# A change to a kernel

A Trainium2 kernel in raw Bass for eight cores. Each change is traced through the code before it is run; then its result is given, and at the end why.

## The inputs

From the reference program:

~~~python
D_MODEL = 1024
BATCH = 8
SEQ = 4096
DEPTH = 2
MEM_LEN = 256
BLOCK = 128
DIFF_HEADS = 8
DIFF_DK = 64
DIFF_DV = 2 * DIFF_DK
SWA_HEADS = 8
SWA_KV_HEADS = 2
SWA_HD = 64
WINDOW = 128
MEM_HEADS = 4
MEM_HD = 128
N_BRANCH = 3
D_FF = 2816
NEG_INF = -1e30
EPS = 1e-6
DIFF_QK_W = DIFF_HEADS * 2 * DIFF_DK
DIFF_V_W = DIFF_HEADS * DIFF_DV
SWA_Q_W = SWA_HEADS * SWA_HD
SWA_KV_W = SWA_KV_HEADS * SWA_HD
MEM_Q_W = MEM_HEADS * MEM_HD
GATE_W = N_BRANCH * D_MODEL
IN_SIZES = [DIFF_QK_W, DIFF_QK_W, DIFF_V_W, SWA_Q_W, SWA_KV_W, SWA_KV_W, MEM_Q_W, GATE_W]
IN_SPLITS = [int(v) for v in np.cumsum(IN_SIZES)[:-1]]
IN_W = int(sum(IN_SIZES))
kernel_name = "hybrid_gated_diffattn_swa_mem_macaron"
def setup_inputs(seed: int = 0) -> dict:
    key = jax.random.key(seed)
    ks = jax.random.split(key, 24)
    L, D, F = DEPTH, D_MODEL, D_FF
    def w(k, shape, fan_in):
        return jax.random.normal(k, shape, jnp.float32) * (fan_in ** -0.5)
    def gain(k, shape):
        return 1.0 + 0.01 * jax.random.normal(k, shape, jnp.float32)
    return {
        "x": jax.random.normal(ks[0], (BATCH, SEQ, D), jnp.float32),
        "mem": jax.random.normal(ks[1], (BATCH, MEM_LEN, D), jnp.float32),
        "ffn1_norm": gain(ks[2], (L, D)),
        "ffn1_wi": w(ks[3], (L, D, 2 * F), D),
        "ffn1_wo": w(ks[4], (L, F, D), F),
        "mix_norm": gain(ks[5], (L, D)),
        "w_in": w(ks[6], (L, D, IN_W), D),
        "diff_lambda": 0.1 * jax.random.normal(ks[7], (L, 4, DIFF_DK), jnp.float32),
        "diff_subnorm": gain(ks[8], (L, DIFF_DV)),
        "swa_sinks": 0.5 * jax.random.normal(ks[9], (L, SWA_HEADS), jnp.float32),
        "mem_norm": gain(ks[10], (L, D)),
        "w_mem_kv": w(ks[11], (L, D, 2 * MEM_Q_W), D),
        "w_br_diff": w(ks[12], (L, DIFF_V_W, D), DIFF_V_W),
        "w_br_swa": w(ks[13], (L, SWA_Q_W, D), SWA_Q_W),
        "w_br_mem": w(ks[14], (L, MEM_Q_W, D), MEM_Q_W),
        "w_out": w(ks[15], (L, D, D), D),
        "ffn2_norm": gain(ks[16], (L, D)),
        "ffn2_wi": w(ks[17], (L, D, 2 * F), D),
        "ffn2_wo": w(ks[18], (L, F, D), F),
        "final_norm": gain(ks[19], (D,)),
    }
~~~

## The kernel

This version passes the check below. Parts that the changes do not touch are left out, as marked.

~~~python
import math
import numpy as np
from contextlib import ExitStack
import concourse.bass as bass
import concourse.mybir as mybir
from concourse.bass_utils import run_bass_kernel_spmd
F32 = mybir.dt.float32
BF16 = mybir.dt.bfloat16
ALU = mybir.AluOpType
AF = mybir.ActivationFunctionType
D = 1024
S = 4096
# ... lines 13 to 18 left out
T = 512
NT = S // T
KC = D // 128
NJ = DFF // 128
NJP = NJ // 2
NEG = -30000.0
# ... lines 25 to 32 stand in the diff
V1W = 66
ENGS = ("pe", "act", "dve", "pool", "sp")
NDSEM = {"sp": 88, "pool": 44}
class Res:
    __slots__ = ("name", "writers", "readers", "base", "dead")
    def __init__(self, name="", base=()):
        self.name = name
        self.writers = []
        self.readers = []
        self.base = list(base)
        self.dead = False
# ... lines 44 to 48 left out
        self.dma = dma
# ... lines 50 to 52 left out
class Rec:
    def __init__(self, nc, stack):
        self.nc = nc
        self.ops = {e: [] for e in ENGS}
        self.esem = {e: stack.enter_context(nc.semaphore("s_" + e)) for e in ENGS if e != "sp"}
        self.dsem = {e: [stack.enter_context(nc.semaphore("d_%s%d" % (e, i))) for i in range(n)]
# ... lines 59 to 64 left out
    def op(self, eng, fn, reads=(), writes=(), dma=False, over=()):
        o = Op(eng, fn, dma)
        deps = {}
        def add(d, strong):
            if d is o:
                return
            k = id(d)
            if k not in deps or (strong and not deps[k][1]):
                deps[k] = (d, strong)
# ... lines 74 to 112 left out
    def plan(self):
        seen = {e: {} for e in ENGS}
        esem = set(id(s) for s in self.esem.values())
        for o in self.seq:
# ... lines 117 to 124 left out
            for k, (sem, val, d) in want.items():
                if any(x is not d and x.snap.get(k, 0) >= val for _, _, x in want.values()):
                    continue
                o.waits.append((sem, val))
            for k, (sem, val, d) in want.items():
# ... lines 130 to 134 left out
            if o.dma or o.needed:
                o.snap = {k: v for k, v in have.items() if k in esem}
            o.deps = None
    def emit(self):
# ... lines 139 to 150 left out
        with nc.Block() as block:
            def run(ename):
                def body(eng):
                    for o in self.ops[ename]:
# ... lines 155 to 159 left out
                        if o.dma:
                            ins.then_inc(o.tok[0], 16)
                        elif o.needed:
                            ins.then_inc(o.tok[0], 1)
# ... lines 164 to 172 left out
        self.res = res
        self.lo = lo
# ... lines 175 to 181 left out
        self.mir = False
        self.on_free = []
    def span(self, off, size, mir=None):
        mir = self.mir if mir is None else mir
        lo = TOT - off - size if mir else off
# ... lines 187 to 190 left out
    def alloc(self, off, size, name, mir=None):
        lo, hi = self.span(off, size, mir)
        assert lo % 4 == 0 and size % 4 == 0
        base = []
        keep = []
        for e in self.live:
            if e[0] < hi and lo < e[1]:
                assert e[3], ("in use", name, e[2].name)
                r = e[2]
                r.dead = True
                base += [(x, False) for x in r.readers] + [(w, True) for w in r.writers]
                if not r.writers:
                    base += list(r.base)
                if e[0] < lo:
                    keep.append([e[0], lo, r, True])
                if hi < e[1]:
                    keep.append([hi, e[1], r, True])
            else:
                keep.append(e)
        res = Res(name, base)
        keep.append([lo, hi, res, False])
        self.live = keep
        ap = self.big[:, lo // 2:hi // 2]
        return Buf(res, lo, hi, ap, ap.bitcast(F32))
    def free(self, *bufs):
        for b in bufs:
            for e in self.live:
                if e[2] is b.res:
                    e[3] = True
        for f in self.on_free:
            f()
class Loader:
    def __init__(self, mem):
        self.mem = mem
        self.q = []
    def add(self, off, size, fn, mir=None, ready=None):
        lo, hi = self.mem.span(off, size, mir)
        self.q.append((lo, hi, fn, ready))
    def pump(self):
        while self.q:
            lo, hi, fn, ready = self.q[0]
            if not self.mem.is_free(lo, hi) or (ready is not None and not ready()):
                return
            self.q.pop(0)
            fn()
class Ctx:
    pass
def mm_group(ps, pairs, start=True, stop=True, skip=False):
    def fn(e):
        ins = None
        n = len(pairs)
        for i, (l, r) in enumerate(pairs):
            ins = e.matmul(ps, lhsT=l, rhs=r, start=(start and i == 0), stop=(stop and i == n - 1),
                           skip_group_check=skip)
        return ins
    return fn
def build():
    nc = bass.Bass("TRN2", target_bir_lowering=False)
    stack = ExitStack()
# ... lines 250 to 252 left out
def _build(nc, stack):
    rec = Rec(nc, stack)
    g = Ctx()
    g.nc, g.rec = nc, rec
    def din(name, shape, dt=F32):
        return nc.dram_tensor(name, list(shape), dt, kind="ExternalInput").ap()
    def scr(name, shape, dt):
        return nc.dram_tensor(name, list(shape), dt, kind="Internal").ap()
# ... lines 261 to 265 left out
    g.w_mem_kv = din("w_mem_kv", [DEPTH, D, D])
    g.w_br_diff = din("w_br_diff", [DEPTH, D, D])
    g.w_br_swa = din("w_br_swa", [DEPTH, 512, D])
    g.w_br_mem = din("w_br_mem", [DEPTH, 512, D])
    g.w_out = din("w_out", [DEPTH, D, D])
    g.gains_d = din("gains", [9, D])
# ... lines 272 to 277 stand in the diff
    g.out = nc.dram_tensor("out", [S, D], F32, kind="ExternalOutput").ap()
    g.R = scr("R", [S, D], F32)
# ... lines 280 to 282 left out
    g.OS = scr("OS", [S, 512], BF16)
    g.OM = scr("OM", [S, 512], BF16)
# ... lines 285 to 293 left out
    g.r_OS = [Res("OS") for t in range(NT)]
    g.r_OM = [Res("OM") for t in range(NT)]
    g.r_W16 = {}
    def sb(name, shape, dt):
        return stack.enter_context(nc.sbuf_tensor(name, list(shape), dt))
    g.BIG = sb("BIG", [128, TOT // 2], BF16)
    g.mem = Mem(g.BIG)
    g.wl = Loader(g.mem)
    g.al = Loader(g.mem)
    g.mem.on_free = [g.wl.pump, g.al.pump]
    g.PS = stack.enter_context(nc.psum_tensor("PS", [128, 4096], F32))
    g.psum = [g.PS[:, i * 512:(i + 1) * 512] for i in range(8)]
    g.psr = [Res("ps%d" % i) for i in range(8)]
    g.W = {}
    g.rc = Res("const")
    g.cb = sb("cb", [128, NC16], BF16)
    g.r_id = Res("ident")
# ... lines 311 to 316 stand in the diff
    rec.op("dve", lambda e: e.memset(g.nhalf, -0.5), writes=[g.r_nh])
    g.qpat = sb("qpat_sb", [128, T], BF16)
    g.grow = [sb("grow%d" % i, [128, D], F32) for i in range(2)]
    g.r_grow = [Res("grow0"), Res("grow1")]
# ... lines 321 to 344 left out
    rec = g.rec
# ... lines 346 to 362 left out
        mem = g.mem
# ... lines 364 to 377 left out
        g, rec = self.g, self.g.rec
# ... lines 379 to 389 left out
OFF_FFN = {"xnT": (0, 8192), "hid": 16384, "sa": (38912, 40960), "rt": (43008, 47104, 51200), "junk": 55296,
           "xr": (57344, 59392), "wo": 61440, "wi": 106496}
def prologue(g):
    rec, mem, sm = g.rec, g.mem, g.small
    mem.mir = False
# ... lines 395 to 446 left out
    def scalars():
# ... lines 448 to 459 left out
        for l in range(DEPTH):
# ... lines 461 to 468 left out
            for i in range(2):
                rec.op("dve", lambda e, i=i, b=b: e.reduce_sum(out=sm[:, b + i:b + i + 1],
                                                               in_=lt.f32[:, i * 64:(i + 1) * 64],
                                                               axis=mybir.AxisListType.X),
# ... lines 473 to 475 left out
            rec.op("dve", lambda e, b=b, li=li: e.scalar_tensor_tensor(out=sm[:, b + 2:b + 3], in0=sm[:, b + 1:b + 2],
                                                                       scalar=-li, in1=sm[:, b:b + 1], op0=ALU.add,
                                                                       op1=ALU.subtract),
                   reads=[g.r_sm], writes=[g.r_sm])
            rec.op("act", lambda e, l=l: e.activation(out=sm[:, 40 + 8 * l:48 + 8 * l],
                                                      in_=sm[:, 40 + 8 * l:48 + 8 * l], func=AF.Exp),
# ... lines 482 to 490 stand in the diff
        mem.free(*(m0 + km + [lp, lt]))
    request_ffn(g, 0, 0, False, {3: first_rows, 7: rest})
def load_T(g, buf, src, t, r_src, nw, c0=0, nc8=8, n=T):
    assert len(r_src.writers) == nw, (r_src.name, t, len(r_src.writers), nw)
    out = buf.ap[:, c0 * n:(c0 + nc8) * n].rearrange("p (c n) -> p c n", c=nc8)
    g.rec.op("sp", lambda e: e.dma_start(out=out, in_=src, transpose=True) if t is None else
             e.dma_start(out=out, in_=src[t * T:(t + 1) * T, :], transpose=True),
             reads=[r_src], writes=[buf.res], dma=True)
def request_ffn(g, l, which, mir, between={}):
    rec, mem = g.rec, g.mem
# ... lines 501 to 537 left out
    rec = g.rec
# ... lines 539 to 559 left out
    rec, mem = g.rec, g.mem
    key = (l, which)
    first = l == 0 and which == 0
    last = l == DEPTH - 1 and which == 1
    mir = (l, which) in ((0, 1), (1, 0))
    mem.mir = mir
# ... lines 566 to 571 left out
    sa = [mem.alloc(o, 2048, "sa") for o in OFF_FFN["sa"]]
# ... lines 573 to 659 left out
    rec = g.rec
# ... lines 661 to 668 left out
O_WKD = 135168
O_MK = 139264
# ... lines 671 to 677 stand in the diff
O_MEMT = 189632
O_WMEM = (151616, 181440)
def request_mix(g, l):
    rec, mem = g.rec, g.mem
    mir = l == 1
    wv = g.w_in[l].rearrange("(c p) n -> p c n", p=128)
    wm = g.w_mem_kv[l].rearrange("(c p) n -> p c n", p=128)
    g.uT = [None] * NT
# ... lines 686 to 696 left out
        for kv in range(2):
# ... lines 698 to 717 left out
        g.uT[t] = b
# ... lines 719 to 721 left out
    for t in range(1, NT):
        g.al.add(O_UT + 8192 * (7 - t), 8192, lambda t=t: ut(t), mir,
                 ready=(lambda: len(g.r_XN[NT - 1].writers) == 4 and g.rows is None) if t == 7 else None)
    def wd(h):
        b = mem.alloc(6144 * (7 - h), 6144, "wdiff", mir)
        g.W[("wd", l, h)] = b
        v = b.ap.rearrange("p (a c n) -> p a c n", a=3, c=KC)
        for a in range(3):
# ... lines 730 to 737 stand in the diff
    mem.mir = mir
    g.al.pump()
    g.wl.pump()
# ... lines 741 to 747 stand in the diff
    QZ = [None, None]
    QM = [None, None]
# ... lines 750 to 764 stand in the diff
        return 6 + npj[0] % 2
    def Wsm(c, col, n=128):
        o = c * SM_W + col - DIFF_W
        return wsm.ap[:, o:o + n]
    def proj(t):
# ... lines 770 to 773 left out
        def q(cs):
            pi = pjbank()
            ps = g.psum[pi]
# ... lines 777 to 779 left out
            rec.op("dve", lambda e: e.tensor_scalar(out=QZ[b].ap[0:64, o:o + T], in0=ps[0:64, :], scalar1=0.125,
                                                    scalar2=None, op0=ALU.mult), reads=[g.psr[pi]], writes=[QZ[b].res])
            rec.op("act", lambda e: e.mul(out=QZ[b].ap[64:128, o + T:o + 2 * T], in_=ps[64:128, :], mul=0.125),
                   reads=[g.psr[pi]], writes=[QZ[b].res])
        def k(kv):
            pi = pjbank()
# ... lines 786 to 794 stand in the diff
            ub = g.uT[t].ap
            def mm(e):
                ins = None
                for blk in range(4):
                    for c in range(KC):
                        o = c * T + blk * 128
                        ins = e.matmul(ps[:, blk * 128:(blk + 1) * 128], lhsT=ub[:, o:o + 128], rhs=Wsm(c, 3712),
                                       start=(c == 0), stop=(c == KC - 1))
                return ins
# ... lines 804 to 807 left out
        def m(hm):
            pi = pjbank()
            ps = g.psum[pi]
            rec.op("pe", mm_group(ps, [(Wsm(c, 3840 + hm * 128), U(c)) for c in range(KC)]),
                   reads=[wsm.res, g.uT[t].res], writes=[g.psr[pi]])
            rec.op("act", lambda e: e.copy(out=QM[b].ap[:, hm * T:(hm + 1) * T], in_=ps), reads=[g.psr[pi]],
                   writes=[QM[b].res])
        for kv in range(2):
            out.append(lambda kv=kv: k(kv))
        out.append(v)
        for cs in range(4):
            out.append(lambda cs=cs: q(cs))
# ... lines 820 to 827 stand in the diff
    memT = g.memT
    for hm in range(4):
        pi = pjbank()
        ps = g.psum[pi]
        rec.op("pe", mm_group(ps[:, 0:MEM], [(WM(c, hm * 128, 128), memT.ap[:, c * MEM:(c + 1) * MEM]) for c in range(KC)]),
# ... lines 833 to 835 left out
    for mc in range(2):
        pi = pjbank()
        ps = g.psum[pi]
        rec.op("pe", mm_group(ps, [(memT.ap[:, c * MEM + mc * 128:c * MEM + (mc + 1) * 128], WM(c, 512, 512))
                                   for c in range(KC)]),
               reads=[wm[0].res, wm[1].res, memT.res], writes=[g.psr[pi]])
        rec.op("dve", lambda e, mc=mc, ps=ps: e.tensor_copy(out=mv3[:, 4 * mc:4 * mc + 4, 0:128],
                                                            in_=ps.rearrange("p (b n) -> p b n", n=128)),
# ... lines 844 to 857 stand in the diff
    def emit_qk(it, i, t):
        b = t % 2
        sb_i = i % 2
        Sb = g.psum[sb_i]
        p = P[i % 4]
        if it[0] == "s":
            _, qb, cs = it
            kv = cs // 2
            n = 4 * t + qb
# ... lines 867 to 900 stand in the diff
                                        QM[b].ap[:, hm * T:(hm + 1) * T])]),
                   reads=[mk.res, QM[b].res], writes=[g.psr[sb_i]])
            rec.op("act", lambda e: e.activation(out=p.ap, in_=Sb, func=AF.Exp, scale=128.0 ** -0.5),
                   reads=[g.psr[sb_i]], writes=[p.res])
    nob = [0]
    def emit_pv(it, i, t):
        p = P[i % 4]
        if it[0] == "s":
            _, qb, cs = it
            kv = cs // 2
            n = 4 * t + qb
            ws = (1,) if n == 0 else (0, 1)
# ... lines 913 to 942 left out
        else:
# ... lines 944 to 946 left out
            for half in range(2):
                bk = 2 + (nob[0] - 1 + half) % 4
                def pvm(e, half=half, bk=bk):
                    ins = None
                    for q2 in range(2):
                        qb = half * 2 + q2
                        ins = e.matmul(g.psum[bk][:, q2 * OR:(q2 + 1) * OR], lhsT=p.ap[:, qb * 128:(qb + 1) * 128],
# ... lines 954 to 957 left out
                if mc == 1:
                    den, r_den = denm[nden[1] % 2]
                    nden[1] += 1
                    o3 = g.psum[bk][:, 0:2 * OR].rearrange("p (h n) -> p h n", n=OR)
                    rec.op("dve", lambda e, o3=o3, den=den: e.reciprocal(out=den, in_=o3[:, :, 128]), reads=[g.psr[bk]],
                           writes=[r_den])
                    ov = omb.ap.rearrange("p (q n) -> p q n", q=4)[:, half * 2:half * 2 + 2, hm * 128:(hm + 1) * 128]
                    rec.op("dve", lambda e, o3=o3, ov=ov, den=den: e.tensor_tensor(
# ... lines 966 to 984 stand in the diff
                                                  in_=osb.ap.rearrange("p (q n) -> p q n", q=4)),
               reads=[osb.res], writes=[g.r_OS[t]], dma=True)
# ... lines 987 to 993 stand in the diff
O_PD = 170240
O_OSB = 178432
# ... lines 996 to 1001 left out
def ka_init(g, l, kb):
    rec, mem = g.rec, g.mem
    out = []
    for m in range(2):
        b = mem.alloc(O_KA + 16384 * kb + 8192 * m, 8192, "KA")
        lo = 64 * (1 - m)
        rec.op("pool", lambda e, b=b, lo=lo: e.memset(b.ap[lo:lo + 64, :], 0.0), writes=[b.res])
        rec.op("pool", lambda e, b=b, lo=lo: e.dma_start(out=b.ap[lo:lo + 3, :], in_=g.kpat_d[:, :]), writes=[b.res],
               dma=True, over=[b.res])
        out.append(b)
# ... lines 1012 to 1017 stand in the diff
    mem.mir = mir
# ... lines 1019 to 1025 stand in the diff
        rec.op("pool", lambda e, v3=v3: e.memset(v3[:, :, 128:VS], 1.0), writes=[Vh[b].res])
    Vr = [[Res("Vh", [(w, True) for w in Vh[b].res.writers]) for t in range(NT)] for b in range(2)]
    NQ = 3
    QA = [[mem.alloc(O_QA + 2048 * b + 1024 * m, 1024, "QA") for m in range(2)] for b in range(NQ)]
    for b in range(NQ):
        for m in range(2):
            lo = 64 * (1 - m)
# ... lines 1033 to 1039 left out
    rec.op("sp", lambda e: e.dma_start(out=g.dgain[:], in_=g.dsub_d[l].partition_broadcast(128)),
           writes=[g.r_dgain], dma=True)
    rec.op("dve", lambda e: e.tensor_scalar(out=g.dgain[:], in0=g.dgain[:], scalar1=1.0 - li, scalar2=None, op0=ALU.mult),
# ... lines 1043 to 1048 stand in the diff
    def O(r):
        o = (4 + r // 3) * 512 + (r % 3) * OR
        return g.PS[:, o:o + OR]
    def wd(h, a, c):
        o = a * 1024 + c * 128
        return g.W[("wd", l, h)].ap[:, o:o + 128]
    def pieces(h, t, pis=(PJ, PJ, PJ)):
        kb = h % 2
        qb = (h * NT + t) % NQ
# ... lines 1058 to 1113 stand in the diff
        for qt in range(NT):
            for kb in range(4 * (qt + 1)):
# ... lines 1116 to 1131 stand in the diff
            f()
    pre = precast_ops(g, l, 1) + (precast_ops(g, l + 1, 0) if l + 1 < DEPTH else [])
# ... lines 1134 to 1137 left out
    def pv(h, qt, kb, pb):
        hb = h % 2
        j0 = max(kb - 4 * qt, 0)
        for bk in range(3):
# ... lines 1142 to 1144 left out
            def mm(e, rs_=rs_):
                ins = None
                for r in rs_:
                    j, m = r // 2, r % 2
                    ins = e.matmul(O(r), lhsT=Pd[pb].ap[:, m * T + j * 128:m * T + (j + 1) * 128],
                                   rhs=Vh[hb].ap[:, kb * VS:kb * VS + OR], start=(kb == 0 and r % 3 == 0),
                                   stop=(kb == 4 * qt + j), skip_group_check=True)
                return ins
# ... lines 1153 to 1164 left out
    def epilogue(h, qt):
# ... lines 1166 to 1205 left out
        pending.append((nst[0] + 4, e3))
        pending.append((nst[0] + 6, lambda: e4((0, 1))))
        pending.append((nst[0] + 7, lambda: e4((2, 3))))
    nst = [0]
    queue = []
    for i, (h, qt, kb) in enumerate(steps):
# ... lines 1212 to 1217 stand in the diff
        qb = (h * NT + qt) % NQ
        dl = kb - 4 * qt
        c0 = 128 * dl if dl > 0 else 0
        def qk(e):
            ins = None
            for m in range(2):
                Sb = Sslot[sl][:, m * T:(m + 1) * T]
                ins = e.matmul(Sb[:, c0:T], lhsT=KA[hb][m].ap[:, kb * 128:(kb + 1) * 128], rhs=QA[qb][m].ap[:, c0:T],
                               start=True, stop=(dl < 0), skip_group_check=True)
                if dl >= 0:
                    ins = e.matmul(Sb[:, c0:c0 + 128], lhsT=g.identb, rhs=g.tri, start=False, stop=True,
                                   skip_group_check=True)
            return ins
        rec.op("pe", mk_qk(KA, QA, Sslot, g, hb, sl, qb, kb, dl, c0),
               reads=[KAr[hb][kb // 4], QA[qb][0].res, QA[qb][1].res, g.rc], writes=r_S[sl])
        bias = 2.0 ** (-(h + 1)) * 128.0 * dl
        rec.op("act", lambda e, pb=pb, c0=c0, bias=bias, sl=sl: e.activation(
            out=Pd[pb].ap.rearrange("p (m n) -> p m n", m=2)[:, :, c0:T],
            in_=Sslot[sl].rearrange("p (m n) -> p m n", m=2)[:, :, c0:T], func=AF.Exp, bias=bias),
# ... lines 1237 to 1244 stand in the diff
        if len(queue) > LAG:
            pv(*queue.pop(0))
    while queue:
        nst[0] += 1
        pv(*queue.pop(0))
# ... lines 1250 to 1253 left out
    for kb in range(2):
# ... lines 1255 to 1263 left out
def mk_qk(KA, QA, Sslot, g, hb, sl, qb, kb, dl, c0):
    def qk(e):
        ins = None
        for m in range(2):
            Sb = Sslot[sl][:, m * T:(m + 1) * T]
            ins = e.matmul(Sb[:, c0:T], lhsT=KA[hb][m].ap[:, kb * 128:(kb + 1) * 128], rhs=QA[qb][m].ap[:, c0:T],
                           start=True, stop=(dl < 0), skip_group_check=True)
            if dl >= 0:
                ins = e.matmul(Sb[:, c0:c0 + 128], lhsT=g.identb, rhs=g.tri, start=False, stop=True,
# ... lines 1273 to 1283 stand in the diff
OFF_M2 = {"rt": (165888, 169984, 174080, 184320), "junk": 178176, "xr": (180224, 182272)}
def request_merge(g, l):
    rec, mem = g.rec, g.mem
    mir = l == 1
# ... lines 1288 to 1296 left out
    def br(oc):
        b = mem.alloc(O_BR[oc], 4096, "br", mir)
        g.W[("br", l, oc)] = b
        v = b.ap.rearrange("p (k n) -> p k n", n=128)
        for k0, nk, src in ((0, 8, g.w_br_diff), (8, 4, g.w_br_swa), (12, 4, g.w_br_mem)):
            sv = src[l].rearrange("(k p) n -> p k n", p=128)
            rec.op("pool", lambda e, k0=k0, nk=nk, sv=sv: e.dma_start(out=v[:, k0:k0 + nk, :],
                                                                      in_=sv[:, :, oc * 128:(oc + 1) * 128]),
                   writes=[b.res], dma=True)
    def wo():
        b = mem.alloc(O_M2WO, 16384, "m2wo", mir)
        g.W[("m2wo", l)] = b
        sv = g.w_out[l].rearrange("(k p) n -> p k n", p=128)
        for k0 in (0, 4):
            rec.op("pool", lambda e, k0=k0: e.dma_start(
                out=b.ap.rearrange("p (k n) -> p k n", k=8)[:, k0:k0 + 4, :], in_=sv[:, k0:k0 + 4, :]),
# ... lines 1313 to 1324 stand in the diff
        g.mu[0] = mem.alloc(O_U[0], 8192, "mu", mir)
        load_T(g, g.mu[0], g.XN, 0, g.r_XN[0], 4)
    def od0():
        g.mod[0] = mem.alloc(O_ODT[0], 8192, "mod", mir)
        load_T(g, g.mod[0], g.OD, 0, g.r_OD[0], 8 * (l + 1) if False else 8)
# ... lines 1330 to 1335 stand in the diff
    mem.mir = mir
    g.al.pump()
# ... lines 1338 to 1348 stand in the diff
    rows = Rows(g, OFF_M2, 4)
    mg = [mem.alloc(O_MG + 1024 * k, 1024, "mg") for k in range(8)]
# ... lines 1351 to 1358 left out
        for br in range(3):
# ... lines 1360 to 1371 left out
        for br, k0, nk, src, o in ((0, 0, 8, mod[b], 0), (1, 8, 4, mos[b], 0), (2, 12, 4, mos[b], 4)):
# ... lines 1373 to 1375 left out
        for br in range(3):
# ... lines 1377 to 1384 left out
    for t in range(NT):
        b = t % 2
        lastt = t == NT - 1
        if t + 1 < NT:
# ... lines 1389 to 1395 stand in the diff
            branches(t, oc, sgs)
            if lastt:
                mem.free(g.W[("br", l, oc)], g.W[("wg", l, oc)])
            if oc + 1 < KC:
                sgs = gates(t, oc + 1)
            elif t + 1 < NT:
# ... lines 1402 to 1407 stand in the diff
            mem.mir = mir
            load_T(g, g.xn[0], g.XN, 0, g.r_XN[0], 4)
# ... lines 1410 to 1429 left out
    mem.free(*([mu[1], mod[1], mos[1], wob] + mg + sg + mm_ + rows.bufs()))
    g.rows = None
def make_consts():
    c = np.zeros((128, NC16), np.float32)
    j = np.arange(128)[:, None].astype(np.float64)
# ... lines 1435 to 1451 stand in the diff
    shared = {
        "ffn1_wi": f(inp["ffn1_wi"]), "ffn2_wi": f(inp["ffn2_wi"]),
# ... lines 1454 to 1457 left out
        "gains": np.stack([n1[0], mx[0], n2[0], n1[1], mx[1], n2[1], f(inp["final_norm"]), mn[0], mn[1]]),
        "dsub": f(inp["diff_subnorm"]),
# ... lines 1460 to 1466 stand in the diff
        m["x"] = f(inp["x"][b])
        m["mem"] = f(inp["mem"][b])
        maps.append(m)
# ... lines 1470 to 1472 left out
    res = run_bass_kernel_spmd(nc, make_in_maps(inp), core_ids=list(range(NB)))
    return np.stack([np.asarray(r["out"]) for r in res.results], axis=0).astype(np.float32)
~~~

## The check

Each version is built for the chip and then run in the instruction-level simulator with its race detector on. The run must end, and the outputs must be finite and agree with the reference within bounds. A version can fail by a data race, a semaphore race, a deadlock, NaN or inf, wrong values, a read of memory that it has not written, or a refusal by the build. The simulator fills memory that was never written with NaN and refuses most reads of bytes that still belong to an earlier tile.

## Change 1, to the kernel above

~~~diff
--- before.py
+++ after.py
@@ -25,8 +25,9 @@
 DIFF_W = 3072
 WIN_A = 4352
 SM_W = WIN_A - DIFF_W
-C_IDENT, C_TRI, C_SWAMB = 0, 128, 256
-NC16 = 2304
+C_IDENT, C_TRI, C_SWM = 0, 128, 256
+NC16 = 768
+BIGP = 3.0e38
 TOT = 196608
 VS = 130
 OR = 129
@@ -272,6 +273,8 @@
     g.cf32_d = din("cf32", [128, NC16])
     g.qpat_d = din("qpat", [3, T])
     g.kpat_d = din("kpat", [3, S])
+    g.qs_d = din("qs", [2, 5, 8, T])
+    g.kss_d = din("kss", [2, 5, 2, T])
     g.dsub_d = din("dsub", [DEPTH, 128])
     g.dlam_d = din("diff_lambda", [DEPTH, 256])
     g.sinks_d = din("swa_sinks", [DEPTH, 8])
@@ -311,6 +314,7 @@
     rec.op("pool", lambda e: e.dma_start(out=g.cb[:, 0:128], in_=g.cf32_d[:, 0:128]), writes=[g.r_id], dma=True)
     g.identb = g.cb[:, C_IDENT:C_IDENT + 128]
     g.tri = g.cb[:, C_TRI:C_TRI + 128]
+    g.swm = g.cb[:, C_SWM:C_SWM + 512]
     g.small = sb("small", [128, 64], F32)
     g.nhalf = g.small[:, 60:64]
     g.r_nh = Res("nhalf")
@@ -482,9 +486,8 @@
                    reads=[g.r_sm], writes=[g.r_sm])
     def rest():
         scalars()
-        for f, w in ((128, 1024), (1152, NC16 - 1152)):
-            rec.op("pool", lambda e, f=f, w=w: e.dma_start(out=g.cb[:, f:f + w], in_=g.cf32_d[:, f:f + w]),
-                   reads=[g.r_id], writes=[g.rc], dma=True)
+        rec.op("pool", lambda e: e.dma_start(out=g.cb[:, 128:NC16], in_=g.cf32_d[:, 128:NC16]), reads=[g.r_id],
+               writes=[g.rc], dma=True)
         for lo in (0, 64):
             rec.op("pool", lambda e, lo=lo: e.dma_start(out=g.qpat[lo:lo + 3, :], in_=g.qpat_d[:, :]), writes=[g.rc],
                    dma=True)
@@ -671,7 +674,7 @@
 O_MV = 141312
 O_QZ = 143424
 O_QM = 159808
-O_KD = 168000
+O_KD = (168000, 0, 4096, 8192)
 O_V1 = 174144
 O_P = 177344
 O_OSM = 181440
@@ -730,8 +733,9 @@
             c0 = a * 1024 + h * 128
             rec.op("pool", lambda e, a=a, c0=c0: e.dma_start(out=v[:, a, :, :], in_=wv[:, :, c0:c0 + 128]),
                    writes=[b.res], dma=True)
+    g.swa_t = 0
     for h in range(8):
-        g.wl.add(6144 * (7 - h), 6144, lambda h=h: wd(h), mir)
+        g.wl.add(6144 * (7 - h), 6144, lambda h=h: wd(h), mir, ready=lambda h=h: g.swa_t >= min(h + 2, 6))
 def swa_mem(g, l):
     rec, mem, sm = g.rec, g.mem, g.small
     mir = l == 1
@@ -741,7 +745,14 @@
     wsm, wkd = g.W[("wsm", l)], g.W[("wkd", l)]
     esink = sm[:, 40 + 8 * l:48 + 8 * l]
     P = [mem.alloc(O_P + 1024 * i, 1024, "P") for i in range(4)]
-    KD = [mem.alloc(O_KD + 2048 * i, 2048, "KD") for i in range(3)]
+    KD = [[mem.alloc(o + 2048 * e, 2048, "KD") for e in range(2)] for o in O_KD]
+    def kd_init(i):
+        for hh in range(2):
+            b, lo = KD[i][hh], 64 * (1 - hh)
+            rec.op("dve", lambda e, b=b, lo=lo: e.memset(b.ap[lo:lo + 64, :], 0.0), writes=[b.res])
+            rec.op("pool", lambda e, b=b, lo=lo, i=i: e.dma_start(
+                out=b.ap[lo:lo + 5, :].rearrange("p (k n) -> p k n", k=2), in_=g.kss_d[i % 2]), writes=[b.res], dma=True,
+                over=[b.res])
     V1 = [mem.alloc(O_V1 + 1056 * i, 1056, "V1") for i in range(3)]
     mk = mem.alloc(O_MK, 2048, "mk")
     mv = mem.alloc(O_MV, 2080, "mv")
@@ -750,15 +761,25 @@
     def qalloc(b):
         QZ[b] = mem.alloc(O_QZ + 8192 * b, 8192, "QZ")
         QM[b] = mem.alloc(O_QM + 4096 * b, 4096, "QM")
+    def qinit(b):
         q4 = QZ[b].ap.rearrange("p (c e n) -> p c e n", c=4, e=2)
         rec.op("dve", lambda e: e.memset(q4[64:128, :, 0, :], 0.0), writes=[QZ[b].res])
         rec.op("dve", lambda e: e.memset(q4[0:64, :, 1, :], 0.0), writes=[QZ[b].res])
+        for e2 in range(2):
+            lo = 64 * (1 - e2)
+            rec.op("pool", lambda e, e2=e2, lo=lo: e.dma_start(
+                out=q4[lo:lo + 5, :, e2, :], in_=g.qs_d[b].rearrange("r (c e) n -> r c e n", e=2)[:, :, e2, :]),
+                writes=[QZ[b].res], dma=True, over=[QZ[b].res])
     qalloc(0)
-    for i in range(3):
-        v3 = V1[i].ap.rearrange("p (b n) -> p b n", n=V1W)
-        rec.op("dve", lambda e, v3=v3: e.memset(v3[:, :, 64:66], 1.0), writes=[V1[i].res])
     mv3 = mv.ap.rearrange("p (b n) -> p b n", n=VS)
-    rec.op("dve", lambda e: e.memset(mv3[:, :, 128:130], 1.0), writes=[mv.res])
+    def inits():
+        kd_init(0)
+        qinit(0)
+        for i in range(3):
+            v3 = V1[i].ap.rearrange("p (b n) -> p b n", n=V1W)
+            rec.op("dve", lambda e, v3=v3: e.memset(v3[:, :, 64:66], 1.0), writes=[V1[i].res])
+        rec.op("dve", lambda e: e.memset(mv3[:, :, 128:130], 1.0), writes=[mv.res])
+        kd_init(1)
     npj = [0]
     def pjbank():
         npj[0] += 1
@@ -786,9 +807,11 @@
             ps = g.psum[pi]
             rec.op("pe", mm_group(ps, [(wkd.ap[:, c * 256 + kv * 128:c * 256 + (kv + 1) * 128], U(c)) for c in range(KC)]),
                    reads=[wkd.res, g.uT[t].res], writes=[g.psr[pi]])
-            kd = KD[t % 3]
-            rec.op("dve", lambda e: e.tensor_copy(out=kd.ap[:, kv * T:(kv + 1) * T], in_=ps), reads=[g.psr[pi]],
-                   writes=[kd.res])
+            for hh in range(2):
+                kd, lo = KD[t % 4][hh], 64 * hh
+                rec.op("dve", lambda e, kd=kd, lo=lo: e.tensor_copy(out=kd.ap[lo:lo + 64, kv * T:(kv + 1) * T],
+                                                                    in_=ps[lo:lo + 64, :]),
+                       reads=[g.psr[pi]], writes=[kd.res])
         def v():
             pi = pjbank()
             ps = g.psum[pi]
@@ -820,8 +843,10 @@
         for hm in range(4):
             out.append(lambda hm=hm: m(hm))
         return out
-    for f in proj(0):
+    for i, f in enumerate(proj(0)):
         f()
+        if i == 4:
+            inits()
     wm = [g.W[("wmem", l, 0)], g.W[("wmem", l, 1)]]
     def WM(c, o, n):
         return wm[c // 4].ap[:, (c % 4) * D + o:(c % 4) * D + o + n]
@@ -844,14 +869,17 @@
                reads=[g.psr[pi]], writes=[mv.res])
     mem.free(wm[0], wm[1], memT)
     qalloc(1)
+    qinit(1)
+    kd_init(2)
+    kd_init(3)
     osb = mem.alloc(O_OSM, 4096, "osb")
     omb = mem.alloc(O_OSM + 4096, 4096, "omb")
     dens = [(sm[:, 32 + 4 * i:36 + 4 * i], Res("den")) for i in range(2)]
     denm = [(sm[:, 8 + 2 * i:10 + 2 * i], Res("denm")) for i in range(2)]
     nden = [0, 0]
     nit = [0]
-    def kblk(kv, n):
-        return KD[(n // 4) % 3].ap[:, kv * T + (n % 4) * 128:kv * T + (n % 4 + 1) * 128]
+    def kblk(kv, n, hh):
+        return KD[(n // 4) % 4][hh].ap[:, kv * T + (n % 4) * 128:kv * T + (n % 4 + 1) * 128]
     def vblk(kv, n):
         o = ((n % 4) * 2 + kv) * V1W
         return V1[(n // 4) % 3].ap[:, o:o + 65]
@@ -867,34 +895,23 @@
             ws = (1,) if n == 0 else (0, 1)
             def qk(e):
                 ins = None
-                first = True
                 for hh in range(2):
                     for w in ws:
                         o = cs * 1024 + hh * T + qb * 128
-                        ins = e.matmul(Sb[:, hh * 256 + w * 128:hh * 256 + (w + 1) * 128], lhsT=kblk(kv, n - 1 + w),
-                                       rhs=QZ[b].ap[:, o:o + 128], start=first, stop=False, skip_group_check=True)
-                        first = False
-                mb = C_SWAMB + 2 * cs * 256
-                if n == 0:
-                    for hh in range(2):
-                        ins = e.matmul(Sb[:, hh * 256 + 128:hh * 256 + 256], lhsT=g.identb,
-                                       rhs=g.cb[:, mb + hh * 256 + 128:mb + hh * 256 + 256], start=False, stop=(hh == 1),
-                                       skip_group_check=True)
-                else:
-                    ins = e.matmul(Sb, lhsT=g.identb, rhs=g.cb[:, mb:mb + 512], start=False, stop=True,
-                                   skip_group_check=True)
+                        ins = e.matmul(Sb[:, hh * 256 + w * 128:hh * 256 + (w + 1) * 128], lhsT=kblk(kv, n - 1 + w, hh),
+                                       rhs=QZ[b].ap[:, o:o + 128], start=(hh == 0 and w == ws[0]),
+                                       stop=(hh == 1 and w == 1), skip_group_check=True)
                 return ins
-            rd = [QZ[b].res, KD[(n // 4) % 3].res, g.rc]
+            rd = [QZ[b].res] + [x.res for x in KD[(n // 4) % 4]]
             if n > 0:
-                rd.append(KD[((n - 1) // 4) % 3].res)
+                rd += [x.res for x in KD[((n - 1) // 4) % 4]]
             rec.op("pe", qk, reads=rd, writes=[g.psr[sb_i]])
+            pa, sa, ma = p.ap, Sb, g.swm
             if n == 0:
-                rec.op("act", lambda e: e.activation(out=p.ap.rearrange("p (a b) -> p a b", a=2)[:, :, 128:256],
-                                                     in_=Sb.rearrange("p (a b) -> p a b", a=2)[:, :, 128:256],
-                                                     func=AF.Exp), reads=[g.psr[sb_i]], writes=[p.res])
-            else:
-                rec.op("act", lambda e: e.activation(out=p.ap, in_=Sb, func=AF.Exp), reads=[g.psr[sb_i]],
-                       writes=[p.res])
+                pa, sa, ma = [x.rearrange("p (a b) -> p a b", a=2)[:, :, 128:256] for x in (pa, sa, ma)]
+            rec.op("act", lambda e: e.activation(out=pa, in_=sa, func=AF.Exp), reads=[g.psr[sb_i]], writes=[p.res])
+            rec.op("dve", lambda e: e.tensor_tensor(out=pa, in0=pa, in1=ma, op=ALU.min), reads=[p.res, g.rc],
+                   writes=[p.res])
         else:
             _, hm, mc = it
             rec.op("pe", mm_group(Sb, [(mk.ap[:, hm * MEM + mc * 128:hm * MEM + (mc + 1) * 128],
@@ -966,19 +983,24 @@
                         out=ov, in0=o3[:, :, 0:128], in1=den.unsqueeze(2).to_broadcast([128, 2, 128]),
                         op=ALU.mult), reads=[g.psr[bk], r_den], writes=[omb.res])
     for t in range(NT):
+        g.swa_t = t
+        g.wl.pump()
         items = [("s", qb, cs) for qb in range(4) for cs in range(4)] + [("m", hm, mc) for hm in range(4) for mc in range(2)]
         fill = proj(t + 1) if t + 1 < NT else []
         nf = len(fill)
         if t == NT - 1:
             mem.free(wsm, wkd)
             att_begin(g, l)
+            fill = [lambda t2=t2: first_keys(g, l, t2, pjbank()) for t2 in range(NT)]
+            nf = NT
         for i, it in enumerate(items):
             emit_qk(it, nit[0] + i, t)
             while fill and (nf - len(fill)) * 22 <= i * nf:
                 fill.pop(0)()
-            if i >= 1:
-                emit_pv(items[i - 1], nit[0] + i - 1, t)
-        emit_pv(items[-1], nit[0] + len(items) - 1, t)
+            if i >= 2:
+                emit_pv(items[i - 2], nit[0] + i - 2, t)
+        for i in (len(items) - 2, len(items) - 1):
+            emit_pv(items[i], nit[0] + i, t)
         nit[0] += len(items)
         r0 = t * T
         rec.op("sp", lambda e, r0=r0: e.dma_start(out=g.OS[r0:r0 + T, :].rearrange("(q p) n -> p q n", p=128),
@@ -987,7 +1009,7 @@
         rec.op("sp", lambda e, r0=r0: e.dma_start(out=g.OM[r0:r0 + T, :].rearrange("(q p) n -> p q n", p=128),
                                                   in_=omb.ap.rearrange("p (q n) -> p q n", q=4)),
                reads=[omb.res], writes=[g.r_OM[t]], dma=True)
-    mem.free(*(P + KD + V1 + QZ + QM + [mk, mv, osb, omb]))
+    mem.free(*(P + [x for k in KD for x in k] + V1 + QZ + QM + [mk, mv, osb, omb]))
 O_KA = 114688
 O_VH = 147456
 O_QA = 164096
@@ -1012,6 +1034,18 @@
     return out
 def att_begin(g, l):
     g.KA = [ka_init(g, l, 0), None]
+    g.KAr = [ka_res(g.KA[0]), None]
+def ka_res(ka):
+    return [Res("KA", [(w, True) for m in range(2) for w in ka[m].res.writers]) for t in range(NT)]
+def first_keys(g, l, t, pi):
+    rec = g.rec
+    w, u, ps = g.W[("wd", l, 0)], g.uT[t], g.psum[pi]
+    rec.op("pe", mm_group(ps, [(w.ap[:, 1024 + c * 128:1024 + (c + 1) * 128], u.ap[:, c * T:(c + 1) * T])
+                               for c in range(KC)]), reads=[w.res, u.res], writes=[g.psr[pi]])
+    for m in range(2):
+        rec.op("dve", lambda e, m=m, ka=g.KA[0][m]: e.tensor_copy(
+            out=ka.ap[64 * m:64 * m + 64, t * T:(t + 1) * T], in_=ps[64 * m:64 * m + 64, :]),
+            reads=[g.psr[pi]], writes=[g.KAr[0][t]])
 def diff_attention(g, l):
     rec, mem, sm = g.rec, g.mem, g.small
     mir = l == 1
@@ -1019,7 +1053,8 @@
     li = 0.8 - 0.6 * math.exp(-0.3 * l)
     g.KA[1] = ka_init(g, l, 1)
     KA = g.KA
-    KAr = [[Res("KA", [(w, True) for m in range(2) for w in KA[kb][m].res.writers]) for t in range(NT)] for kb in range(2)]
+    g.KAr[1] = ka_res(KA[1])
+    KAr = g.KAr
     Vh = [mem.alloc(O_VH + 8320 * b, 8320, "Vh") for b in range(2)]
     for b in range(2):
         v3 = Vh[b].ap.rearrange("p (k n) -> p k n", n=VS)
@@ -1043,6 +1078,7 @@
            reads=[g.r_dgain], writes=[g.r_dgain])
     lam = sm[:, l * 4 + 2:l * 4 + 3]
     PJ = 7
+    NPC = 5
     qhead = [None] * NQ
     Sslot = [g.PS[:, 0:1024], g.PS[:, 1024:2048]]
     r_S = [[g.psr[0], g.psr[1]], [g.psr[2], g.psr[3]]]
@@ -1058,56 +1094,55 @@
         u = g.uT[t]
         w = g.W[("wd", l, h)]
         out = []
-        def kq(a, p):
+        def unit(a, mms, drain, skip):
             pi = pis[a]
-            ps = g.psum[pi]
-            rec.op("pe", mm_group(ps, [(wd(h, a, c), u.ap[:, c * T:(c + 1) * T]) for c in (2 * p, 2 * p + 1)],
-                                  start=(p == 0), stop=(p == 3)), reads=[w.res, u.res], writes=[g.psr[pi]])
-            if p < 3:
-                return
-            if a == 1:
+            cut = [round(len(mms) * i / NPC + 0.001) for i in range(NPC + 1)]
+            def piece(i):
+                part = mms[cut[i]:cut[i + 1]]
+                def mm(e):
+                    ins = None
+                    for o, l, r, st, sp in part:
+                        ins = e.matmul(g.psum[pi][:, o:o + r.shape[-1]], lhsT=l, rhs=r, start=st, stop=sp,
+                                       skip_group_check=skip)
+                    return ins
+                rec.op("pe", mm, reads=[w.res, u.res], writes=[g.psr[pi]])
+                if i == NPC - 1:
+                    drain(g.psum[pi], pi)
+            return [lambda i=i: piece(i) for i in range(NPC)]
+        def k_out(ps, pi):
+            for m in range(2):
+                rec.op("dve", lambda e, m=m: e.tensor_copy(
+                    out=KA[kb][m].ap[64 * m:64 * m + 64, t * T:(t + 1) * T], in_=ps[64 * m:64 * m + 64, :]),
+                    reads=[g.psr[pi]], writes=[KAr[kb][t]])
+        def q_out(ps, pi):
+            if qhead[qb] != h:
+                qhead[qb] = h
                 for m in range(2):
-                    rec.op("dve", lambda e, m=m: e.tensor_copy(
-                        out=KA[kb][m].ap[64 * m:64 * m + 64, t * T:(t + 1) * T], in_=ps[64 * m:64 * m + 64, :]),
-                        reads=[g.psr[pi]], writes=[KAr[kb][t]])
-            else:
-                if qhead[qb] != h:
-                    qhead[qb] = h
-                    for m in range(2):
-                        lo = 64 * (1 - m)
-                        rec.op("dve", lambda e, m=m, lo=lo: e.tensor_scalar(
-                            out=QA[qb][m].ap[lo:lo + 3, :], in0=g.qpat[lo:lo + 3, :], scalar1=2.0 ** (-(h + 1)),
-                            scalar2=None, op0=ALU.mult), reads=[g.rc], writes=[QA[qb][m].res], over=[QA[qb][m].res])
-                for m in range(2):
-                    rec.op("dve", lambda e, m=m: e.tensor_scalar(out=QA[qb][m].ap[64 * m:64 * m + 64, :],
-                                                                 in0=ps[64 * m:64 * m + 64, :], scalar1=0.125,
-                                                                 scalar2=None, op0=ALU.mult),
-                           reads=[g.psr[pi]], writes=[QA[qb][m].res])
-                if h == 7:
-                    mem.free(u)
-                if t == 7:
-                    mem.free(w)
-        def vp(p):
-            pi = pis[2]
-            ps = g.psum[pi]
-            blk = p
-            def mm(e):
-                ins = None
-                for c in range(KC):
-                    ins = e.matmul(ps[:, blk * 128:(blk + 1) * 128], lhsT=u.ap[:, c * T + blk * 128:c * T + (blk + 1) * 128],
-                                   rhs=wd(h, 2, c), start=(c == 0), stop=(c == KC - 1), skip_group_check=True)
-                return ins
-            rec.op("pe", mm, reads=[w.res, u.res], writes=[g.psr[pi]])
-            if p == 3:
-                dst = Vh[kb].ap.rearrange("p (k n) -> p k n", n=VS)[:, 4 * t:4 * t + 4, 0:128]
-                rec.op("dve", lambda e: e.tensor_copy(out=dst, in_=ps.rearrange("p (k n) -> p k n", n=128)),
-                       reads=[g.psr[pi]], writes=[Vr[kb][t]])
-        for p in range(4):
-            out.append(lambda p=p: kq(1, p))
-        for p in range(4):
-            out.append(lambda p=p: vp(p))
-        for p in range(4):
-            out.append(lambda p=p: kq(0, p))
+                    lo = 64 * (1 - m)
+                    rec.op("dve", lambda e, m=m, lo=lo: e.tensor_scalar(
+                        out=QA[qb][m].ap[lo:lo + 3, :], in0=g.qpat[lo:lo + 3, :], scalar1=2.0 ** (-(h + 1)),
+                        scalar2=None, op0=ALU.mult), reads=[g.rc], writes=[QA[qb][m].res], over=[QA[qb][m].res])
+            for m in range(2):
+                rec.op("dve", lambda e, m=m: e.tensor_scalar(out=QA[qb][m].ap[64 * m:64 * m + 64, :],
+                                                             in0=ps[64 * m:64 * m + 64, :], scalar1=0.125,
+                                                             scalar2=None, op0=ALU.mult),
+                       reads=[g.psr[pi]], writes=[QA[qb][m].res])
+            if h == 7:
+                mem.free(u)
+            if t == 7:
+                mem.free(w)
+        def v_out(ps, pi):
+            dst = Vh[kb].ap.rearrange("p (k n) -> p k n", n=VS)[:, 4 * t:4 * t + 4, 0:128]
+            rec.op("dve", lambda e: e.tensor_copy(out=dst, in_=ps.rearrange("p (k n) -> p k n", n=128)),
+                   reads=[g.psr[pi]], writes=[Vr[kb][t]])
+        def kq_mm(a):
+            return [(0, wd(h, a, c), u.ap[:, c * T:(c + 1) * T], c == 0, c == KC - 1) for c in range(KC)]
+        v_mm = [(b * 128, u.ap[:, c * T + b * 128:c * T + (b + 1) * 128], wd(h, 2, c), c == 0, c == KC - 1)
+                for b in range(4) for c in range(KC)]
+        if h > 0:
+            out += unit(1, kq_mm(1), k_out, False)
+        out += unit(2, v_mm, v_out, True)
+        out += unit(0, kq_mm(0), q_out, False)
         return out
     steps = []
     for h in range(8):
@@ -1116,16 +1151,18 @@
                 steps.append((h, qt, kb))
     HS = 144
     LEAD = 50
+    idle = [0]
     fill = []
     for h in range(8):
         for t in range(NT):
             due = h * HS + 2 * t * (t + 1)
             for i, f in enumerate(pieces(h, t)) if not (h == 0 and t < 3) else ():
-                plan = min(h * HS - LEAD + (t * 12 + i) * HS / 96.0, due - 14 + i)
-                if i >= 8:
+                un, k = i // NPC + (h == 0), i % NPC
+                plan = h * HS - LEAD + (t * 3 + un) * (NPC + 1) + k
+                if un == 2:
                     hp, tp = (h, t - NQ) if t >= NQ else (h - 1, t - NQ + NT)
                     plan = max(plan, hp * HS + 2 * (tp + 1) * (tp + 2))
-                fill.append((plan, due, h, t, f))
+                fill.append((plan, due, k, t, f))
     n0 = 0
     for t in range(3):
         for f in pieces(0, t, ((3 * t) % 4, (3 * t + 1) % 4, (3 * t + 2) % 4)):
@@ -1212,6 +1249,7 @@
         nst[0] = i
         while fill and fill[0][1] <= i:
             fill.pop(0)[4]()
+            idle[0] = i + 1
         hb = h % 2
         sl = i % 2
         pb = i % NPD
@@ -1237,8 +1275,11 @@
             reads=r_S[sl], writes=[Pd[pb].res])
         while pending and pending[0][0] <= i:
             pending.pop(0)[1]()
-        if fill and fill[0][0] <= i:
-            fill.pop(0)[4]()
+        if fill and fill[0][0] <= i and (fill[0][2] > 0 or idle[0] <= i):
+            f = fill.pop(0)
+            f[4]()
+            if f[2] == NPC - 1:
+                idle[0] = i + 2
         if pre and (npre - len(pre)) * (6 * HS) <= i * npre:
             pre.pop(0)()
         queue.append((h, qt, kb, pb))
@@ -1273,11 +1314,11 @@
                                skip_group_check=True)
         return ins
     return qk
-O_BR = (81920, 86016, 73728, 77824, 65536, 69632, 106496, 110592)
+O_BR = (81920, 86016, 73728, 77824, 65536, 69632, 188416, 192512)
 O_M2WO = 90112
 O_U = (49152, 114688)
 O_ODT = (57344, 122880)
-O_OSMT = (188416, 131072)
+O_OSMT = (106496, 131072)
 O_MG = 139264
 O_SG = 147456
 O_M = 159744
@@ -1313,12 +1354,12 @@
                 writes=[b.res], dma=True)
     for oc in range(7):
         g.wl.add(6144 * (7 - oc), 6144, lambda oc=oc: wg(oc), mir)
-    for oc in (6, 7):
-        g.wl.add(O_BR[oc], 4096, lambda oc=oc: br(oc), mir)
     g.wl.add(O_M2WO, 16384, wo, mir)
     for oc in range(6):
         g.wl.add(O_BR[oc], 4096, lambda oc=oc: br(oc), mir)
     g.wl.add(0, 6144, lambda: wg(7), mir)
+    for oc in (6, 7):
+        g.wl.add(O_BR[oc], 4096, lambda oc=oc: br(oc), mir)
     g.mu = [None, None]
     g.mod = [None, None]
     def u0():
@@ -1330,6 +1371,14 @@
     g.od_epoch = l
     g.al.add(O_ODT[0], 8192, od0, mir, ready=lambda: len(g.r_OD[0].writers) == 8 and not g.r_OD[0].readers)
     g.al.add(O_U[0], 8192, u0, mir)
+    g.mos = [None, None]
+    def os0():
+        g.mos[0] = mem.alloc(O_OSMT[0], 8192, "mos", mir)
+        load_osm(g, g.mos[0], 0)
+    g.al.add(O_OSMT[0], 8192, os0, mir)
+def load_osm(g, b, t):
+    load_T(g, b, g.OS, t, g.r_OS[t], 1, 0, 4)
+    load_T(g, b, g.OM, t, g.r_OM[t], 1, 4, 4)
 def merge(g, l):
     rec, mem = g.rec, g.mem
     mir = l == 1
@@ -1338,11 +1387,7 @@
     g.wl.pump()
     kg = g.load_gain(("ffn2", l))
     mu, mod = g.mu, g.mod
-    mos = [mem.alloc(O_OSMT[0], 8192, "mos"), None]
-    def lo(b, t):
-        load_T(g, mos[b], g.OS, t, g.r_OS[t], 1, 0, 4)
-        load_T(g, mos[b], g.OM, t, g.r_OM[t], 1, 4, 4)
-    lo(0, 0)
+    mos = g.mos
     mu[1] = mem.alloc(O_U[1], 8192, "mu")
     mod[1] = mem.alloc(O_ODT[1], 8192, "mod")
     mos[1] = mem.alloc(O_OSMT[1], 8192, "mos")
@@ -1389,7 +1434,7 @@
             nb = (t + 1) % 2
             load_T(g, mu[nb], g.XN, t + 1, g.r_XN[t + 1], 4)
             load_T(g, mod[nb], g.OD, t + 1, g.r_OD[t + 1], 8)
-            lo(nb, t + 1)
+            load_osm(g, mos[nb], t + 1)
         rb = [rows.load(g.R[t * T + s * 128:t * T + (s + 1) * 128, :], [g.r_R[t][s]]) for s in range(2)]
         sgs = pre
         for oc in range(KC):
@@ -1402,6 +1447,7 @@
                 pre = gates(t + 1, 0)
         if t == NT - 2:
             mem.free(mu[0], mod[0], mos[0])
+        if lastt:
             g.xn = [None, None]
             mem.mir = not mir
             g.xn[0] = mem.alloc(OFF_FFN["xnT"][0], 8192, "xnT")
@@ -1435,17 +1481,21 @@
     i = np.arange(128)[None, :].astype(np.float64)
     c[:, C_IDENT:C_IDENT + 128] = np.eye(128)
     c[:, C_TRI:C_TRI + 128] = np.where(j > i, NEG, 0.0)
-    for h in range(8):
-        sl = 2.0 ** (-(h + 1))
-        prev = np.where(j > i, -sl * (i + 128 - j), NEG)
-        cur = np.where(j <= i, -sl * (i - j), NEG)
-        c[:, C_SWAMB + h * 256: C_SWAMB + h * 256 + 128] = prev
-        c[:, C_SWAMB + h * 256 + 128: C_SWAMB + (h + 1) * 256] = cur
+    tri = np.where(j > i, 0.0, BIGP)
+    prev = np.where(j > i, BIGP, 0.0)
+    c[:, C_SWM:C_SWM + 512] = np.concatenate([prev, tri, prev, tri], axis=1)
     il = np.arange(T)
     qpat = np.stack([-(il - il % 2), -(il % 2), np.ones(T)]).astype(np.float32)
     ks = np.arange(S)
     kpat = np.stack([np.ones(S), np.ones(S), ks % 128]).astype(np.float32)
-    return c, qpat, kpat
+    qs = np.zeros((2, 5, 8, T), np.float32)
+    kss = np.zeros((2, 5, 2, T), np.float32)
+    for p in range(2):
+        kss[p] = np.stack([np.ones(T), np.ones(T), il - il % 128, il % 128, np.full(T, p)])[:, None, :]
+        for h in range(8):
+            qs[p, :, h] = 2.0 ** (-(h + 1)) * np.stack([-(il - il % 128) - 512.0 * p, -(il % 128), np.ones(T), np.ones(T),
+                                                        np.full(T, 512.0 if p else -512.0)])
+    return c, qpat, kpat, qs, kss
 def make_in_maps(inp):
     f = lambda a: np.ascontiguousarray(np.asarray(a, dtype=np.float32))
     n1, mx, n2, mn = f(inp["ffn1_norm"]), f(inp["mix_norm"]), f(inp["ffn2_norm"]), f(inp["mem_norm"])
@@ -1460,7 +1510,7 @@
         "diff_lambda": f(inp["diff_lambda"]).reshape(DEPTH, 256),
         "swa_sinks": f(inp["swa_sinks"]),
     }
-    shared["cf32"], shared["qpat"], shared["kpat"] = make_consts()
+    shared["cf32"], shared["qpat"], shared["kpat"], shared["qs"], shared["kss"] = make_consts()
     maps = []
     for b in range(NB):
         m = dict(shared)
~~~

### Trace

**Step 1: the hunks.**
- Constants: `NC16` goes 2304 to 768. `C_SWM` is at 256, width 512. `BIGP` is 3e38.
- New DRAM inputs `qs` [2,5,8,512] and `kss` [2,5,2,512], and a new view `g.swm`.
- `rest`: one Pool DMA of columns 128:768 instead of two.
- `O_KD`: four pairs of key buffers at 168000, 0, 4096 and 8192.
- `request_mix`: the `wd` loads are gated by `g.swa_t`.
- `swa_mem`: `kd_init`, `qinit` and `inits`, split key drains, a min mask on DVE, PV lag 2, and `first_keys` at t = 7.
- Attention: `g.KAr`; projection units in five pieces on bank 7; `idle` pacing.
- Merge: BR 6 and 7 move to 188416 and 192512, `mos[0]` moves to 106496 and is loaded through `g.al`, and `xn[0]` is allocated at the last tile.
- `make_consts` returns five arrays.

**Step 2: is the position term right in value?** The rows multiply to sl·(−i_blk − 512p − i_low + j_blk + j_low ± 512·pk).
- Query parity 0, same tile (pk=0): j−i. Previous tile (pk=1): j−i−512.
- Query parity 1, same tile: −i−512+j+512 = j−i. Previous tile (pk=0): j−i−512.

All four are correct. KD slot i carries `kss_d[i % 2]` and t%4 keeps the parity of t. The values are multiples of 128 up to 896, or at most 127, times a power of two, so bf16 holds them exactly. The old code scaled q by 0.125 at the drain and applied Exp with no scale. That still holds, and the pattern rows are not scaled.

**Step 3: do the rows meet?** `qinit` puts rows at lo = 64 for e2=0 and lo = 0 for e2=1. `kd_init` does the same for hh. Head data sits at 0:64 for hh=0 and 64:128 for hh=1, matching `ps[lo:lo + 64, :]` with lo = 64·hh. `wkd` has 128 columns per kv, and the old matmul against zero-padded QZ needed the keys on both halves. Rows 69:128 (or 5:64) are zero on both sides, from the memsets. The DMA shapes are [5,2,512] into a 1024-element buffer and [5,4,512] into q4. They cast fp32 to bf16 and are issued from Pool, where the Trainium skill's DMA page places casts.

**Step 4: can the unmasked exponential overflow?** The worst case is head 0, current block, j−i = 127: 63.5 plus a score of roughly unit spread. Overflow needs about 88. The result, near 1e28 to 1e30, is finite in bf16. The min with 0 where j > i clears it, and the min with 3e38 leaves kept values alone. 3e38 fits bf16. The mask order prev, tri, prev, tri matches `hh * 256 + w * 128`. For n = 0 all three operands are sliced to 128:256, so nothing unwritten is read. The operands of the min are bf16 SBUF on DVE, both starting at partition 0.

**Step 5: PSUM start flags.** For n=0 the start is at hh=0, w=1, and hh=1 then writes other columns without start. The Trainium skill's PSUM page says a start clears the bits of the whole bank, so later columns overwrite. For n>0 there is one start at w=0 and three followers on disjoint columns. Both give full values without the removed mask matmul.

**Step 6: initialisation after use?** `inits()` runs after index 4 of `proj(0)`: k0, k1, v, q0, q1. `kd_init(0)` clears the half that `k` did not write. `qinit(0)` clears q4[64:128,:,0] and q4[0:64,:,1], while q0 and q1 wrote the complementary quarters. The V1 memset covers columns 64:66, outside the v data. The DMAs list `over`, the form `ka_init` uses after its memset. KD[1] is ready before `proj(1)`, and KD[2] and KD[3] before tile 0. The rule inside `Rec.op` is left out. Reuse at t=4 rewrites only data halves, after the readers of tiles 0 and 1, and the pattern rows stay.

**Step 7: SBUF at 0..12288.** KD[1..3] cover exactly the slots of `wd(7)` (0..6144) and `wd(6)` (6144..12288). Could `wl.pump` at entry take them first? The head is `wd(0)`, which needs `swa_t` ≥ 2, and `request_mix` sets 0, so no. At t=2..6 heads 0..4 load, and head 5 (12288..18432) at 6. Heads 6 and 7 are stopped by `is_free`. The final `mem.free` pumps both before `pieces` looks up `g.W[("wd", l, 7)]`. The xnT buffers of the preceding FFN must be free at entry. Their release is in left-out lines, and that is a residual risk. KD[0] ends at 172096, below V1 at 174144.

**Step 8: first keys.** At t=7, `wsm` and `wkd` are freed and `att_begin` fills KA[0] and builds `KAr[0]` with both DMAs as base. Eight fills against 24 items: the last needs 7·22 ≤ 8i, so i=20, and all are issued. `wd(0)` loaded at t=2, and the uT tiles are kept until h=7. `diff_attention` fills only `g.KAr[1]`, so the same Res objects are read by qk. `pieces` omits K only for h=0.

**Step 9: PV lag.** Item i writes P[i%4] while PV reads i−2, a different slot. Both tail items drain before the tile ends, and V1 with three slots still covers t−1, t and t+1.

**Step 10: units in five pieces.** Cuts for 8 matmuls are 0,2,3,5,6,8; for 32 they are 0,6,13,19,26,32. None is empty, so `ins` is always set. The loop name `l` is local to `mm`. V groups run block by block, so a later start in bank 7 clears only finished groups. The three units of a tile run in list order, and the next unit's first write follows the drain through psr[7]. Due is monotone (112 for t=7, 144 for the next head). For Q, index `un` = 2 holds for h=0 too through `+ (h == 0)`, so the QA reuse clamp applies. At 15 pieces per tile, 24·6 = 144 steps matches HS, and due pops cover any slip. `mem.free(u)` follows Q, the last unit.

**Step 11: merge memory.** `mos[0]` 106496..114688 was uT[0], freed at h=7. `os0` queues behind `od0` and `u0`, so OS and OM are written by then, one writer each. `wo` ends at 106496. BR 6 and 7 take 188416..196608, and rt ends at 188416. Would the next `xn[0]`, mirrored to 188416..196608, collide with BR 6 and 7? It now sits under `if lastt:`, after the oc loop has freed every `br`. For l=1 both reflect to 0..8192. XN[0] already has its four writers.

**Step 12: weighing.** No fault was found. The riskiest new access is the KD buffers placed over the `wd(6)` and `wd(7)` slots, closed by `ready=lambda h=h: g.swa_t >= min(h + 2, 6)` together with `is_free`. Next comes the late init of QZ and KD, closed by disjoint regions and `over`. What remains is the left-out dependency code and the FFN frees. The forecast is a pass.

Verdict before the run: it passes the check (chance of passing: 82 in 100).

### Result

The version passed the check. It also gave the right result on a Trainium2 chip.

## Why change 1 passed

A near version failed with a data race:

~~~text
RaceCondition: Single-core race (core 0)
WRITE(BIG) without proper synchronization with prior op READ(BIG) which is PE instruction #6480, but this WRITE is only synchronized with PE instructions through #6460.
Prior Instruction I-7330 :  PE Matmult out=[dt.float32@PS_set+3584:[[4096, 128], [1, 512]]] in=[dt.bfloat16@BIG_set+38400:[[98304, 128], [1, 512]], dt.bfloat16@BIG_set+22912:[[98304, 128], [1, 128]]] start_tensor_calc=False stop_tensor_calc=False tile_size=(128, 128) tile_position=(0, 0) 
Current Instruction I-73894 : DVE TensorCopy out=[dt.bfloat16@BIG_set+38400:[[98304, 64], [1, 512]]] in=[dt.float32@PS_set+3072:[[4096, 64], [1, 512]]]  update:S[s_dve]++1
~~~

From that version to this one:

~~~diff
--- before.py
+++ after.py
@@ -1044,6 +1044,6 @@
                                for c in range(KC)]), reads=[w.res, u.res], writes=[g.psr[pi]])
     for m in range(2):
-        rec.op("dve", lambda e, m=m: e.tensor_copy(
-            out=g.KA[0][m].ap[64 * m:64 * m + 64, t * T:(t + 1) * T], in_=ps[64 * m:64 * m + 64, :]),
+        rec.op("dve", lambda e, m=m, ka=g.KA[0][m]: e.tensor_copy(
+            out=ka.ap[64 * m:64 * m + 64, t * T:(t + 1) * T], in_=ps[64 * m:64 * m + 64, :]),
             reads=[g.psr[pi]], writes=[g.KAr[0][t]])
 def diff_attention(g, l):
~~~

The easiest place to break is `first_keys`. `op` stores its lambda, and `emit` runs it after both layers are recorded. By then `att_begin` for layer 1 has replaced `g.KA`. The default `ka=g.KA[0][m]` fixes the buffer at recording time, so address and dependency record (`g.KAr[0][t]`) belong to the same layer.

The near version read `g.KA[0][m]` inside the lambda. Layer 0's copy then went to layer 1's mirrored buffer: 196608 − 114688 − 8192 = byte 73728, element 36864. The message's write at 38400 is 1536 further, t = 3, on 64 partitions (m = 0), from bank 6. The prior read's weight at 22912 is byte 45824, which is 2816 bytes, or element 1408 = 1024 + 3·128, into the head-0 slot at 43008. That is key chunk c = 3, into bank 7. Its moving operand is thus likely `g.uT[4]`, chunk 3 (`O_UT` is not printed). The recorder had no edge for those bytes, because it had tracked another buffer. The message gives the missing order; the cause comes from the code. `w`, `u` and `ps` are locals, already bound to their layer.

The trace in hindsight. The trace got the outcome, but not by examining the riskiest point. Step 8 checked `KAr[0]` and the shared Res objects, and never asked when the lambda reads `g.KA`. Step 12 ranked the `KD` slots and late inits above it. The passing result settles, for the simulator, the doubts left in step 6 (`Rec.op` and `over`) and step 7 (FFN buffers free at entry). Both rested on left-out lines, as did step 11's placing of `uT[0]` at 106496, since `O_UT` is not printed. The reported right result on a chip adds evidence for that run.

To carry over. When a change records deferred lambdas that read a shared field such as `g.KA`, and another layer later reassigns that field, check that the buffer is bound at recording time, so that the emitted address matches the tracked resource.
